# A change to a kernel

A Trainium2 kernel in raw Bass. Each change is traced through the code before it is run; then its result is given, and at the end why.

## The inputs

From the reference program:

~~~python
D_MODEL = 1024
BATCH = 1
SEQ = 256
DEPTH = 2
DA_HEADS = 4
DA_HEAD_DIM = 64
DA_V_DIM = 2 * DA_HEAD_DIM
ROPE_THETA = 500000.0
ROPE_ROT_DIM = DA_HEAD_DIM // 4
Q_BLOCK = 128
RET_HEADS = 4
RET_QK_DIM = 64
RET_V_DIM = 2 * RET_QK_DIM
RET_CHUNK = 128
RET_ROPE_THETA = 10000.0
DA_Q_W = DA_HEADS * 2 * DA_HEAD_DIM
DA_K_W = DA_HEADS * 2 * DA_HEAD_DIM
DA_V_W = DA_HEADS * DA_V_DIM
RET_Q_W = RET_HEADS * RET_QK_DIM
RET_K_W = RET_HEADS * RET_QK_DIM
RET_V_W = RET_HEADS * RET_V_DIM
RET_G_W = RET_V_W
GATE_W = 2 * D_MODEL
IN_W = DA_Q_W + DA_K_W + DA_V_W + RET_Q_W + RET_K_W + RET_V_W + RET_G_W + GATE_W
D_FF = 2816
N_EXPERTS = 8
TOP_K = 2
N_DENSE = (DEPTH + 1) // 2
N_MOE = DEPTH // 2
EPS = 1e-6
kernel_name = "hybrid_diffattn_retention_gated_moe"
_drawn_inputs = setup_inputs
def setup_inputs(seed: int = 0) -> dict:
    key = jax.random.key(seed)
    ks = jax.random.split(key, 24)
    f32 = jnp.float32
    def nrm(k, shape, fan_in):
        return jax.random.normal(k, shape, f32) * (fan_in ** -0.5)
    def gain(k, shape):
        return 1.0 + 0.05 * jax.random.normal(k, shape, f32)
    x = jax.random.normal(ks[0], (BATCH, SEQ, D_MODEL), f32)
    positions = jnp.broadcast_to(jnp.arange(SEQ, dtype=jnp.int32)[None, :], (BATCH, SEQ))
    return {
        "x": x,
        "positions": positions,
        "attn_norm": gain(ks[1], (DEPTH, D_MODEL)),
        "w_in": nrm(ks[2], (DEPTH, D_MODEL, IN_W), D_MODEL),
        "da_q_norm": gain(ks[3], (DEPTH, DA_HEAD_DIM)),
        "da_k_norm": gain(ks[4], (DEPTH, DA_HEAD_DIM)),
        "lam_q1": 0.1 * jax.random.normal(ks[5], (DEPTH, DA_HEAD_DIM), f32),
        "lam_k1": 0.1 * jax.random.normal(ks[6], (DEPTH, DA_HEAD_DIM), f32),
        "lam_q2": 0.1 * jax.random.normal(ks[7], (DEPTH, DA_HEAD_DIM), f32),
        "lam_k2": 0.1 * jax.random.normal(ks[8], (DEPTH, DA_HEAD_DIM), f32),
        "da_subln": gain(ks[9], (DEPTH, DA_V_DIM)),
        "w_proj_da": nrm(ks[10], (DEPTH, DA_V_W, D_MODEL), DA_V_W),
        "w_proj_ret": nrm(ks[11], (DEPTH, RET_V_W, D_MODEL), RET_V_W),
        "w_out": nrm(ks[12], (DEPTH, D_MODEL, D_MODEL), D_MODEL),
        "ffn_norm": gain(ks[13], (DEPTH, D_MODEL)),
        "dense_w1": nrm(ks[14], (N_DENSE, D_MODEL, D_FF), D_MODEL),
        "dense_w3": nrm(ks[15], (N_DENSE, D_MODEL, D_FF), D_MODEL),
        "dense_w2": nrm(ks[16], (N_DENSE, D_FF, D_MODEL), D_FF),
        "w_router": nrm(ks[17], (N_MOE, D_MODEL, N_EXPERTS), D_MODEL),
        "moe_w1": nrm(ks[18], (N_MOE, N_EXPERTS, D_MODEL, D_FF), D_MODEL),
        "moe_w3": nrm(ks[19], (N_MOE, N_EXPERTS, D_MODEL, D_FF), D_MODEL),
        "moe_w2": nrm(ks[20], (N_MOE, N_EXPERTS, D_FF, D_MODEL), D_FF),
    }
def setup_inputs(seed=0):
    import zlib
    import numpy as np
    out = dict(_drawn_inputs(seed))
    spreads = {}
    factors = {}
    for name, (base, spread) in spreads.items():
        noise = np.random.default_rng([zlib.crc32(name.encode()), seed]).standard_normal(out[name].shape)
        drawn = base * np.exp(spread * noise) if base else spread * noise
        out[name] = __import__('jax').numpy.asarray(drawn.astype(out[name].dtype))
    for name, factor in factors.items():
        out[name] = (out[name] * factor).astype(out[name].dtype)
    return out
~~~

## The kernel

This version passes the check below. Parts that the changes do not touch are left out, as marked.

~~~python
import math
from contextlib import ExitStack
import numpy as np
import concourse.bass as bass
from concourse import mybir
F32 = mybir.dt.float32
F32R = mybir.dt.float32r
I32 = mybir.dt.int32
U32 = mybir.dt.uint32
ALU = mybir.AluOpType
ACT = mybir.ActivationFunctionType
AX = mybir.AxisListType
P = 128
SEQ = 256
TT = SEQ // P
D = 1024
KC = D // P
# ... lines 18 to 23 left out
FF = 2816
FC = FF // P
E = 8
# ... lines 27 to 32 left out
UNIT = 2048
RAW, SPLIT = 6, 3
SLICES = FF // 256
IN_GROUPS = IN_W // 512
MIX_UNITS = 2 * IN_GROUPS + 4 + 4
FFN_UNITS = 2 * SLICES + FC // 2
WIDE = FF // 512
PIECES = WIDE + 1
MIX_BASE = [0, MIX_UNITS + FFN_UNITS]
DENSE_BASE = MIX_UNITS
MOE_BASE = MIX_BASE[1] + MIX_UNITS
OVER_BASE = MOE_BASE + E * FFN_UNITS
FEW = 64
SMALL = (2, 4, 6, 7)
BY_COUNT = {1: 0, 2: 6, 3: 1, 4: 5, 5: 2, 6: 4, 7: 3}
# ... lines 48 to 54 stand in the diff
def moe_orders():
    chain = [load for p in CHAIN for load in loads_of(p)]
    few = [load for p in SMALL for load in loads_of(p)]
    n_chain, n_few = (sum(count for _, _, count in loads) for loads in (chain, few))
    loaded, taken, done, n = [], [], 0, 0
# ... lines 60 to 72 left out
LOADS, TAKEN = moe_orders()
# ... lines 74 to 85 left out
Y_ZERO = E * P
# ... lines 87 to 89 left out
ZQK, ZV, ZR, ZRV, ZG = 0, 2048, 3072, 4096, 5120
SGA, SGB = 6144, 8192
# ... lines 92 to 95 left out
    at, out = 0, {}
# ... lines 97 to 126 left out
def build(nc, x, boot_d, positions, units_d, pairs_d, lasts_d, zeros_d, cols_d, rows_d, out):
    ctx = ExitStack()
    with ctx:
        def sb(name, shape, dt=F32):
            return ctx.enter_context(nc.sbuf_tensor(name, shape, dt))
        def sem(name):
            return ctx.enter_context(nc.semaphore(name))
# ... lines 134 to 146 left out
        sel = over("sel", 2 * TT * P)
        few_at = place[0]
        selT = over("selT", 2 * TT * P)
# ... lines 150 to 156 left out
        few_gT = over("few_gT", FC * FEW)[:, :].rearrange("p (c n) -> p c n", c=FC)
# ... lines 158 to 174 left out
        raw = sb("raw", [P, RAW, UNIT])
        wh_at = (nc.sbuf_base + 31) // 32 * 32
        wh = sb("wh", [P, SPLIT, UNIT], F32R)
        y_back_rows = nc.alloc_sbuf_tensor_at("y_back_rows", [P, D], F32, offset=wh_at)
        wl = sb("wl", [P, SPLIT, UNIT], F32R)
# ... lines 180 to 182 left out
        ys = nc.alloc_sbuf_tensor_at("ys", [P, TT, D], F32, offset=xt_at + 4 * 2 * KC * P)
# ... lines 184 to 191 left out
        y_d = nc.dram_tensor("y_rows", (Y_ZERO + 1, D), F32, kind="Internal").ap()
# ... lines 193 to 196 left out
        ident, mask, iota, before, fold, freq, g_sub, g_qk_t = (
            col(n) for n in ("ident", "mask", "iota", "before", "fold", "freq", "g_sub", "g_qk_t"))
# ... lines 199 to 237 left out
        comb = sb("comb", [P, TT, E])
# ... lines 239 to 252 left out
        ps = ctx.enter_context(nc.psum_tensor("ps", [P, 8, 512], F32))
# ... lines 254 to 263 left out
        lo_ready = sem("lo_ready")
        unit_used = sem("unit_used")
# ... lines 266 to 314 left out
        g_lo = sem("g_lo")
# ... lines 316 to 329 left out
        table_ready = sem("table_ready")
        sel_ready = sem("sel_ready")
        sel_tile = sem("sel_tile")
        gat = sem("gat")
        gat_hi = sem("gat_hi")
# ... lines 335 to 341 stand in the diff
        order_ready = sem("order_ready")
        y_back = [sem(f"y_back{r}") for r in range(4)]
        few_sig = sem("few_sig")
        few_half = sem("few_half")
# ... lines 346 to 348 left out
        few_lo = sem("few_lo")
        few_y = sem("few_y")
        few_sent = sem("few_sent")
# ... lines 352 to 356 left out
        few_sel_cp = sem("few_sel_cp")
        few_sum = [sem(f"few_sum{n}") for n in range(2)]
# ... lines 359 to 363 left out
        h_add = sem("h_add")
# ... lines 365 to 367 left out
        def l_no(p):
            return CHAIN.index(p) if isinstance(p, int) else p - len(SMALL)
# ... lines 370 to 373 left out
        def gate_places(p, s):
            bank = 6 * ((s + turn(p)) % 2)
            if s < WIDE:
                return ps[:, bank, :], ps[:, bank + 1, :], 512, slice(4 * s, 4 * s + 4)
            return ps[:, bank, 0:256], ps[:, bank, 256:512], 256, slice(4 * s, 4 * s + 2)
        def few_places(p, s):
            if s < WIDE:
                return ps[:, 2, 0:256], ps[:, 3, 0:256], 256
            return ps[:, 2, 0:P], ps[:, 2, P:2 * P], P
        def down_banks(p):
# ... lines 384 to 392 stand in the diff
            return few_no(p) * PIECES + s + 1
        def bank_free(p, s):
            return pieces_done(p, s) - 2 if s >= 2 else pieces_done(p, 0) - 1
        def boot(at, width):
            return boot_d[P * at:P * (at + width)].rearrange("(p n) -> p n", p=P)
        class Units:
# ... lines 399 to 405 left out
            def count(self, j):
                n = self.number(j)
                return self.at(used(n) if n < OVER_BASE else n + 1, self.per)
# ... lines 409 to 411 left out
            def splits(self, j):
                return self.at(self.split_no(j) + 1, self.per)
# ... lines 414 to 418 left out
            def split_slot(self, j):
                return self.split_no(j) % SPLIT
            def in_ring(self, j):
                return self.raw_slots == RAW and self.number(j) >= MOE_BASE
            def raw(self, j):
                n = self.number(j)
                if self.in_ring(j):
                    i, half = LOAD_OF[n]
                    return ring[i % RING][:, half * UNIT:(half + 1) * UNIT]
                return raw[:, n % self.raw_slots, :]
# ... lines 429 to 440 left out
        def load_unit(eng, U, j, of):
            m = U.number(j) - U.raw_slots
            if U.i is not None:
                eng.wait_ge(lo_ready, U.splits(j) - U.raw_slots)
            elif m >= 0:
                eng.wait_ge(lo_ready, SPLIT_NO[m] + 1)
            eng.dma_start(U.raw(j), of).then_inc(landed[U.number(j) % U.raw_slots], 16)
        def last_in(slots):
            return max(n for n in range(MOE_BASE) if n % RAW in slots)
        def load_ring(eng, i, e):
            p, j, count = LOADS[i]
            if i >= RING:
                q, first, n = LOADS[i - RING]
                m = NUMBER[q, first + n - 1]
                eng.wait_ge(*((unit_used, used(m)) if is_whole(m) else (lo_ready, SPLIT_NO[m] + 1)))
# ... lines 456 to 459 left out
            else:
                slots = {0: (0, 1), 2: (2, 3), 3: (4, 5)}[i]
                eng.wait_ge(lo_ready, SPLIT_NO[last_in(slots)] + 1)
            to = ring[i % RING]
            if count == 2:
                eng.dma_start(to, pairs_d[e * (FFN_UNITS // 2) + j // 2]).then_inc(loaded[i % RING], 16)
            else:
                eng.dma_start(to[:, 0:UNIT], lasts_d[e]).then_inc(loaded[i % RING], 16)
# ... lines 468 to 474 left out
        def split_hi(act, U, j):
            act.wait_ge(*U.landed(j))
            v = U.slot_free(j)
            if v is not None:
                act.wait_ge(unit_used, v)
            nc.scalar.activation(wh[:, U.split_slot(j), :], U.raw(j), ACT.Copy).then_inc(hi_ready, 1)
# ... lines 481 to 486 left out
        def split_lo(dve, U, j):
            dve.wait_ge(hi_ready, U.splits(j))
            v = U.slot_free(j)
            if v is not None:
                dve.wait_ge(unit_used, v)
            s = U.split_slot(j)
            nc.vector.tensor_tensor(wl[:, s, :], U.raw(j), wh[:, s, :].bitcast(F32),
                                    ALU.subtract).then_inc(lo_ready, 1)
        def product(o, xh, xl, bh, bl, start, stop):
            nc.tensor.matmul(o, xh, bh, start=start, stop=False)
            nc.tensor.matmul(o, xh, bl, start=False, stop=False)
            return nc.tensor.matmul(o, xl, bh, start=False, stop=stop)
# ... lines 499 to 519 left out
        def gemm_unit(pe, U, j, outs, xT, chunks, start, stop, between=None, first_tile=None):
# ... lines 521 to 540 left out
        tok = [slice(t * P, (t + 1) * P) for t in range(TT)]
        gT3 = [g[:, :].rearrange("p (c t n) -> p c t n", c=FC, t=TT) for g in (gT_h, gT_l)]
        moe_gT3 = [g[:, :].rearrange("p (c t n) -> p c t n", c=FC, t=1) for g in (moe_gT_h, moe_gT_l)]
# ... lines 544 to 550 left out
        def _(sp):
# ... lines 552 to 555 left out
            for n, (u, at, width) in enumerate(FIRST_PARTS):
                sp.dma_start(raw[:, u, at:at + width], boot(XT_PARTS[-1] + u * UNIT + at, width)).then_inc(first_part[n], 16)
# ... lines 558 to 586 left out
            with sp.If(n_over > 0):
                sp.wait_ge(unit_used, OVER_BASE)
                with sp.Fori(0, n_over) as k:
                    e = sp.value_load(otab[0:1, bass.ds(k + 8, 1)], min_val=0, max_val=E - 1)
                    U = Units(OVER_BASE, k, FFN_UNITS, SPLIT)
                    for u in range(FFN_UNITS):
                        if u < FFN_UNITS - 1:
                            of = pairs_d[e * (FFN_UNITS // 2) + u // 2][:, (u % 2) * UNIT:(u % 2 + 1) * UNIT]
                        else:
                            of = lasts_d[e]
                        load_unit(sp, U, u, of)
            out_v = out[0].rearrange("(t p) d -> p t d", p=P)
            sp.wait_ge(h_add, n_over * 4 + 6)
            sp.dma_start(out_v[:, :, 0:512], h[:, :, 0:512]).then_inc(stored, 16)
            sp.wait_ge(h_add, n_over * 4 + 7)
            sp.dma_start(out_v[:, 0, 512:D], h[:, 0, 512:D]).then_inc(stored, 16)
            sp.wait_ge(stored, 48)
        @block.gpsimd
        def _(pool):
# ... lines 606 to 610 left out
            def root(to, of):
                n_roots[0] += 1
                pool.wait_ge(ms_ready, n_roots[0])
                nc.gpsimd.tensor_tensor(to, of, nhalf[:, 0:of.shape[-1]], ALU.pow).then_inc(rs_ready, 1)
            for l in range(DEPTH):
# ... lines 616 to 637 left out
                if l == 0:
                    for e in range(1, E):
                        pool.dma_start(y_d[e * P:(e + 1) * P, :], zeros_d).then_inc(y_zero, 16)
            pool.wait_ge(unit_used, MIX_BASE[1] + MIX_UNITS)
            pool.dma_start(y_d[Y_ZERO:Y_ZERO + 1, :], zeros_d[0:1, :]).then_inc(y_sent, 16)
            def rows_in(d, n_rows, e):
                return d[0:n_rows, :].rearrange("(e r) d -> e r d", r=P)[e]
            def store_rows(p, e):
                pool.wait_ge(y_cp, 2 * l_no(p) + 2)
                pool.wait_ge(y_sent, 16 + 16 * l_no(p))
                pool.dma_start(rows_in(y_d, Y_ZERO, e), ys[:, 0, :]).then_inc(y_sent, 16)
            def few_store_rows(p, e):
# ... lines 650 to 658 stand in the diff
                           for p in range(1, E)]
            for p, j in IN_USE:
                if j == FFN_UNITS - 1 and p in CHAIN:
                    store_rows(p, order[p])
                elif j == FFN_UNITS - 1 and p != SMALL[-1]:
                    few_store_rows(p, order[p])
            pool.wait_ge(y_sent, 16 + 16 * len(CHAIN))
            pool.wait_ge(few_sent, 32 * (len(SMALL) - 1))
# ... lines 667 to 673 left out
        def _(act):
# ... lines 675 to 706 left out
            def mixers(l):
                U = Units(MIX_BASE[l])
                gain = g_attn[:, l, :]
                if l == 0:
                    first = mx(ZQK, KC)
# ... lines 712 to 735 left out
                def evac(g):
                    act.wait_ge(unit_used, U.count(2 * g + 1))
                    if g == 0:
                        act.wait_ge(rs_ready, ROOTS * l + 1)
                    for t in range(TT):
                        acc = ps[:, 2 * (g % 2) + t, :]
                        if g < 2:
                            to = mx(ZQK + t * 1024 + g * 512, 512)
                        elif g < 6:
                            to = mx((ZR, ZRV, ZG, ZV)[g - 2] + t * 512, 512)
                        else:
                            to = mx((SGA, SGB)[(g - 6) // 2] + t * 1024 + (g % 2) * 512, 512)
# ... lines 748 to 759 left out
                def exps(k):
                    act.wait_ge(nb_ready, 3 * l + k + 1)
                    for c in range(2):
                        for hd in ((0, 1), (2, 3), (0, 1, 2, 3))[k]:
                            t, n = (1, SEQ) if k < 2 else (0, P)
                            bank = (6, 6, 4)[k] + c
# ... lines 766 to 784 left out
                def yt(r):
                    act.wait_ge(yt_tr, 4 * l + r + 1)
                    c = 2 * (r % 2)
                    to = YR_h[:, c:c + 2].rearrange("p c t n -> p c (t n)") if r < 2 else two_chunks(0, c)
# ... lines 789 to 846 left out
            def h_copy(r):
                act.wait_ge(xt_tr, 8 + r + 1)
                nc.scalar.activation(XT_f[:, 2 * r:2 * r + 2, :], ps[:, 4 + r, :].rearrange("p (a n) -> p a n", a=2),
                                     ACT.Copy).then_inc(xf_act, 1)
            def half_squares(half, tiles=range(TT)):
                to = mx(ZQK, 2048).rearrange("p (t n) -> p t n", t=TT)
# ... lines 853 to 857 left out
            def dense():
                def sigm(j):
                    act.wait_ge(unit_used, Units(DENSE_BASE).count(2 * j + 1))
# ... lines 861 to 898 left out
            for t in range(TT):
                act.wait_ge(logit, t + 1)
                nc.scalar.activation(lgT[:, tok[t]], ps[:, 2 * t, 0:P], ACT.Copy).then_inc(lgt_cp, 1)
            half_squares(1, (1,))
            def gathered_hi(base):
                for n in range(2):
                    act.wait_ge(gat, base + n + 1)
                    nc.scalar.activation(XT_h[:, 4 * n:4 * n + 4, 0], ps[:, 6 + n, :].rearrange("p (c n) -> p c n", c=4),
                                         ACT.Copy).then_inc(gat_hi, 1)
# ... lines 908 to 910 left out
            def few_rows_whole(p):
                for n in range(2):
                    act.wait_ge(few_rows_tr, few_no(p) + n + 1)
                    nc.scalar.activation(few_X[:, 4 * n:4 * n + 4], ps[:, FEW_ROWS[n], :].rearrange("p (c a n) -> p c a n", c=4, a=2),
                                         ACT.Copy).then_inc(few_rows, 1)
            def rows_hi(p, n):
                act.wait_ge(xr_tr, 2 * (l_no(p) - 1) + n + 1)
                nc.scalar.activation(XT_h[:, 4 * n:4 * n + 4, 0],
                                     ps[:, rows_bank(p) + n, :].rearrange("p (c n) -> p c n", c=4),
                                     ACT.Copy).then_inc(xr_hi, 1)
            def sigm(p, U, j0, s):
                z, _, width, _ = gate_places(p, s)
                act.wait_ge(unit_used, U.count(j0 + 4 * s + 1))
                act.wait_ge(g_half, pieces_done(p, s) - 1)
                nc.scalar.activation(moe_sgm[:, 0:width], z, ACT.Sigmoid).then_inc(sig_done, 1)
            def hi(p, s):
                _, _, width, chunks = gate_places(p, s)
                act.wait_ge(g_tr, pieces_done(p, s))
# ... lines 929 to 931 left out
            def few_sigm(p, U, s):
                z, _, width = few_places(p, s)
                act.wait_ge(unit_used, U.count(4 * s + 1))
                if few_done(p, s) > 1:
                    act.wait_ge(few_half, few_done(p, s) - 1)
                nc.scalar.activation(few_sgm[:, 0:width], z, ACT.Sigmoid).then_inc(few_sig, 1)
            def few_copy(p, s):
                act.wait_ge(few_tr, few_done(p, s))
# ... lines 940 to 945 left out
            def few_unit(p, U, j):
# ... lines 947 to 952 left out
                if u == 0:
                    few_sigm(p, U, WIDE)
                    few_copy(p, WIDE - 1)
                if u == 1:
                    few_copy(p, WIDE)
                if u == 8 and few_no(p) % 2 == 1 and few_no(p) + 1 < len(SMALL):
# ... lines 959 to 972 stand in the diff
                if u < 0 and k == 2:
                    sigm(p, U, 0, s)
                if u < 0 and k == 3 and s >= 1:
                    hi(p, s - 1)
                if u == 0:
                    sigm(p, U, 0, WIDE)
                    hi(p, WIDE - 1)
# ... lines 980 to 985 left out
                if u == 6 and scatter is not None:
                    act.wait_ge(st_tr, scatter)
                    nc.scalar.activation(selT[:, 0:SEQ], ps[:, 6, 0:SEQ], ACT.Copy).then_inc(st_cp, 1)
                then = ahead_of(U, j)
                if then is not None and not (scatter is None and (p, j) == (0, 0)):
                    split_hi(act, *then)
                if u == SLICES - 1:
# ... lines 993 to 999 stand in the diff
            def late_expert(p, U, first, scatter):
                gathered_hi(first)
                for j in range(AHEAD):
                    split_hi(act, U, j)
                for j in range(FFN_UNITS):
                    large_unit(p, U, j, scatter)
# ... lines 1006 to 1019 left out
            act.wait_ge(h_add, n_over * 4 + 8)
            act.dma_start(out[0, P:SEQ, 512:D], h[:, 1, 512:D]).then_inc(stored, 16)
        @block.tensor
        def _(pe):
            def transpose(o, i):
                return nc.tensor.transpose(o, i, ident)
# ... lines 1026 to 1039 left out
            def mixers(l):
# ... lines 1041 to 1058 left out
                def ret_scores(hd):
                    part = slice((hd % 2) * HD, (hd % 2 + 1) * HD)
                    q, k = retT[part, hd // 2], retT[part, 2 + hd // 2]
                    bank = 4 + hd % 2
# ... lines 1063 to 1104 left out
                for n in range(2 * IN_GROUPS):
# ... lines 1106 to 1110 left out
                    outs = [(ps[:, 2 * (g % 2) + t, :], t) for t in range(TT)]
# ... lines 1112 to 1183 left out
                for u in range(4):
# ... lines 1185 to 1187 left out
                    outs = [(ps[:, 2 * n + t, :], t) for t in range(TT)]
# ... lines 1189 to 1191 left out
            def dense():
                U = Units(DENSE_BASE)
                def g_transposes(j):
                    pe.wait_ge(g_ready, j + 1)
                    if j >= 2:
                        pe.wait_ge(g_lo, j - 1)
# ... lines 1198 to 1203 left out
                for j in range(SLICES):
                    if j >= 2:
                        pe.wait_ge(g_ready, j - 1)
                    outs = [(ps[:, 2 * (j % 2) + t, :], t) for t in range(TT)]
# ... lines 1208 to 1217 left out
                for u in range(SLICES - 2):
                    pe.wait_ge(g_lo, u + 1)
# ... lines 1220 to 1222 left out
                pe.wait_ge(g_lo, SLICES)
                pe.wait_ge(lo_ready, U.splits(FFN_UNITS - 1))
                for n in range(2):
                    for u in (SLICES - 2, SLICES - 1):
                        s = U.split_slot(2 * SLICES + u)
                        for a in range(2):
                            b = slice(a * D + n * 512, a * D + (n + 1) * 512)
                            for banks, t in down_outs:
                                last = product(ps[:, banks[n], :], gT3[0][:, 2 * u + a, t], gT3[1][:, 2 * u + a, t],
                                               wh[:, s, b], wl[:, s, b], False, u == SLICES - 1 and a == 1)
                            if n == 1 and u == SLICES - 2 and a == 0:
                                norm_T(2, 0)
                        if n == 1:
# ... lines 1236 to 1254 stand in the diff
                for _ in range(WARM):
                    nc.tensor.matmul(ps[:, 7, 0:P], ones[:, :], ones[:, :], start=True, stop=True)
            warm_up()
            mixers(0)
            dense()
# ... lines 1260 to 1269 left out
            def keep_busy_wide():
                pe.wait_ge(lo_ready, SPLIT_NO[MOE_BASE] + 1)
# ... lines 1272 to 1295 left out
            for t in range(TT):
                pe.wait_ge(lgt_cp, t + 1)
                nc.tensor.matmul(ps[:, 2 * t + 1, 0:E], lgT[:, tok[t]], fold, start=True, stop=True).then_inc(logit, 1)
# ... lines 1299 to 1323 left out
            def gather_rows(p):
                pe.wait_ge(chain_sel, l_no(p))
# ... lines 1326 to 1349 left out
            def g_transposes(p, s):
                width = gate_places(p, s)[2]
                pe.wait_ge(g_ready, pieces_done(p, s))
                pe.wait_ge(g_lo, pieces_done(p, s) - 1)
                for a in range(width // P):
                    last = transpose(ps[:, TURNED, a * P:(a + 1) * P], moe_gbuf[:, a * P:(a + 1) * P])
                last.then_inc(g_tr, 1)
            def scatter(p, b, q, r):
                n, t = divmod(r, 2)
                if r == 0:
                    pe.wait_ge(st_cp, q)
                if t == 0:
                    pe.wait_ge(y_cp, 2 * l_no(p) + n + 1)
# ... lines 1363 to 1384 stand in the diff
                z1, z3, _, _ = gate_places(p, s)
                if k == 0:
                    pe.wait_ge(g_ready, bank_free(p, s))
                if s < WIDE:
                    gemm_unit(pe, U, j0 + j, [((z1, z3)[k // 2], b)], (XT_h, XT_l),
                              range(4 * (k % 2), 4 * (k % 2) + 4), k % 2 == 0, k % 2 == 1)
                else:
                    gemm_unit(pe, U, j0 + j, [(ps[:, 6 * ((s + turn(p)) % 2), :], b)], (XT_h, XT_l),
                              range(4 * k, 4 * k + 4), k == 0, k == 1)
            def large_unit(p, U, j, x_ready, scatter_at=None):
                u = j - 2 * SLICES
                if u < 0:
# ... lines 1397 to 1399 left out
                    if j == 4 and not (isinstance(p, int) and p == 0):
                        pe.wait_ge(y_cp, 2 * l_no(p))
# ... lines 1402 to 1405 left out
                if u == 2 and scatter_at is None and p != CHAIN[-1]:
                    gather_rows(CHAIN[l_no(p) + 1])
                if u == 5 and scatter_at is not None:
                    sel_transposes(p, 0, None)
                if scatter_at is not None and u >= SLICES - 2:
# ... lines 1411 to 1418 stand in the diff
                pe.wait_ge(few_ready, few_done(p, s))
                if few_done(p, s) > 1:
                    pe.wait_ge(few_lo, few_done(p, s) - 1)
                for a in range(few_places(p, s)[2] // P):
                    last = transpose(ps[:, FEW_TURNED, a * P:(a + 1) * P], few_gbuf[:, a * P:(a + 1) * P])
                last.then_inc(few_tr, 1)
            def few_halves(o, x, of, start, stop):
                for half in range(2):
                    at = slice(half * FEW, (half + 1) * FEW)
                    last = nc.tensor.matmul(o[at], x, of[half], start=start, stop=stop, tile_position=(0, half * FEW))
                return last
            def few_gate_unit(p, U, j):
# ... lines 1431 to 1434 left out
                if j == 2 and few_no(p) > 0:
                    pe.wait_ge(few_y, 2 * few_no(p))
                if s > 0 and k == 0:
                    pe.wait_ge(few_half, few_done(p, s - 1))
                if s > 0 and k == 2:
                    pe.wait_ge(few_ready, few_done(p, s - 1))
                pe.wait_ge(*U.landed(j))
                w = U.raw(j).rearrange("p (c n) -> p c n", c=4)
                for a in range(4):
                    c = 4 * (k % 2) + a
                    if s < WIDE:
                        o, of = (z1, z3)[k // 2], [w[:, a, half * width:(half + 1) * width] for half in range(2)]
                    else:
                        o = ps[:, 2, 0:2 * P].rearrange("p (z n) -> p z n", z=2)
                        by_matrix = w[:, a, :].rearrange("p (z h n) -> p z h n", z=2, h=2)
                        of = [by_matrix[:, :, half] for half in range(2)]
                    last = few_halves(o, few_X[:, c, few_no(p) % 2, :], of, c == 0, c == KC - 1)
# ... lines 1452 to 1463 stand in the diff
                u = j - 2 * SLICES
                if u < 0:
                    few_gate_unit(p, U, j)
                    if k == 1 and s >= 1:
                        few_transposes(p, s - 1)
                    return
                few_down_unit(p, U, u)
                if u == 0:
                    few_transposes(p, WIDE)
                if u == 6 and few_no(p) % 2 == 1 and few_no(p) + 1 < len(SMALL):
                    few_gather_rows(SMALL[few_no(p) + 1])
# ... lines 1475 to 1493 stand in the diff
                    few_gather_rows(SMALL[0])
                if p in SMALL:
                    few_unit(p, units_of(p), j)
                else:
                    large_unit(p, units_of(p), j, (xr_lo, 2 * l_no(p) - 1) if p else (gat_lo, 1))
# ... lines 1499 to 1501 left out
            with pe.If(n_over > 0):
                with pe.Fori(0, n_over) as k:
                    pe.wait_ge(h_add, k * 4 + 8)
# ... lines 1505 to 1509 left out
        def _(dve):
# ... lines 1511 to 1515 left out
            tt, ts, stt = nc.vector.tensor_tensor, nc.vector.tensor_scalar, nc.vector.scalar_tensor_tensor
# ... lines 1517 to 1576 left out
            def norm_factors(n):
                dve.wait_ge(sq_done, 2 * n + 2)
                ts(ssq[:, 0:TT], ssq[:, 0:TT], 1.0 / D, EPS, ALU.mult, ALU.add).then_inc(ms_ready, 1)
# ... lines 1580 to 1602 left out
            def mixers(l):
                U = Units(MIX_BASE[l])
                gain = g_attn[:, l, :]
                if l == 0:
                    first = mx(ZQK, KC)
# ... lines 1608 to 1629 left out
                def decay_scores(hd):
                    dve.wait_ge(ret_s, 4 * l + hd + 1)
                    bank = 4 + hd % 2
# ... lines 1633 to 1869 left out
            for t in range(TT):
                dve.wait_ge(logit, 3 + t)
                of = ps[:, 2 * t + 1, 0:E]
# ... lines 1873 to 1914 left out
            def expert_order():
# ... lines 1916 to 1919 left out
                key = load[:, 1, 1:E]
# ... lines 1921 to 1995 left out
            def gate(p, s):
                z, _, width, _ = gate_places(p, s)
                dve.wait_ge(sig_done, pieces_done(p, s))
                dve.wait_ge(g_tr, pieces_done(p, s) - 1)
                tt(moe_gbuf[:, 0:width], z, moe_sgm[:, 0:width], ALU.mult).then_inc(g_half, 1)
            def up(p, U, j0, s):
                _, v, width, _ = gate_places(p, s)
                dve.wait_ge(unit_used, U.count(j0 + min(4 * s + 3, 2 * SLICES - 1)))
                dve.wait_ge(g_half, pieces_done(p, s))
                tt(moe_gbuf[:, 0:width], v, moe_gbuf[:, 0:width], ALU.mult).then_inc(g_ready, 1)
            def lo(p, s):
                _, _, width, chunks = gate_places(p, s)
                dve.wait_ge(g_hi, pieces_done(p, s))
                tt(moe_gT3[1][:, chunks, 0], ps[:, TURNED, 0:width].rearrange("p (a n) -> p a n", n=P),
                   moe_gT3[0][:, chunks, 0].bitcast(F32), ALU.subtract).then_inc(g_lo, 1)
            def rows_lo(p, n):
                dve.wait_ge(xr_hi, 2 * (l_no(p) - 1) + n + 1)
                tt(XT_l[:, 4 * n:4 * n + 4, 0], ps[:, rows_bank(p) + n, :].rearrange("p (c n) -> p c n", c=4),
                   XT_h[:, 4 * n:4 * n + 4, 0].bitcast(F32), ALU.subtract).then_inc(xr_lo, 1)
            def add_rows(r):
                t, a = divmod(r, 2)
                dve.wait_ge(y_back[r], 16)
                if a == 1:
                    dve.wait_ge(h_add, r)
                stt(h[:, t, :], back[r][:, 0:D], tw[:, 1 + a, t:t + 1], h[:, t, :], ALU.mult, ALU.add)\
                    .then_inc(h_add, 1)
            def add_back(q, e, r):
                n, t = divmod(r, 2)
                dve.wait_ge(sc_done, q * 4 + (r - 3))
                dve.wait_ge(h_add, q * 4 + 4)
                v = h[:, t, n * 512:(n + 1) * 512]
                stt(v, ps[:, 4 + r, :], comb[:, t, bass.ds(e, 1)], v, ALU.mult, ALU.add).then_inc(h_add, 1)
            def few_gate(p, s):
                z, _, width = few_places(p, s)
                dve.wait_ge(few_sig, few_done(p, s))
                if few_done(p, s) > 1:
                    dve.wait_ge(few_tr, few_done(p, s) - 1)
                tt(few_gbuf[:, 0:width], z, few_sgm[:, 0:width], ALU.mult).then_inc(few_half, 1)
            def few_up(p, U, s):
                _, v, width = few_places(p, s)
                dve.wait_ge(unit_used, U.count(min(4 * s + 3, 2 * SLICES - 1)))
                dve.wait_ge(few_half, few_done(p, s))
                tt(few_gbuf[:, 0:width], v, few_gbuf[:, 0:width], ALU.mult).then_inc(few_ready, 1)
            def few_copy(p, s):
                dve.wait_ge(few_hi, few_done(p, s))
# ... lines 2041 to 2045 left out
                ins.then_inc(few_lo, 1)
            def few_unit(p, U, j):
# ... lines 2048 to 2059 left out
                if u == 1:
                    few_copy(p, WIDE)
                if u == 3 and few_no(p) % 2 == 1 and few_no(p) + 1 < len(SMALL):
                    few_select(SMALL[few_no(p) + 1:few_no(p) + 3])
                if u == 2 and p == SMALL[-1]:
                    few_select_last()
            def few_add(r):
# ... lines 2067 to 2074 stand in the diff
                first = isinstance(p, int) and p == 0
                if u < 0 and k == 0 and s >= 1:
                    up(p, U, 0, s - 1)
                if u < 0 and k == 2:
                    gate(p, s)
# ... lines 2080 to 2113 left out
            few_last = None
            for p, j in IN_USE:
                if p in SMALL:
                    if (p, j) == (SMALL[-1], 0):
                        dve.wait_ge(order_ready, 1)
                        few_last = dve.value_load(otab[0:1, 1 + BY_COUNT[p]:2 + BY_COUNT[p]], min_val=1, max_val=MIDDLE)
# ... lines 2120 to 2134 left out
def unit_order(inp):
# ... lines 2136 to 2138 left out
    def unit(chunks):
        order.append(np.stack(chunks, 1).reshape(P, 4 * 512))
# ... lines 2141 to 2153 left out
    def ffn(w1, w3, w2, wide):
        w1, w3, w2 = rows_by_chunk(w1), rows_by_chunk(w3), rows_by_chunk(w2)
        for s in range(wide):
            for w in (w1, w3):
                for half in range(2):
                    unit([w[half * 4 + c][:, s * 512:(s + 1) * 512] for c in range(4)])
        for j in range(2 * wide, SLICES):
# ... lines 2161 to 2168 stand in the diff
    for e in range(E):
        ffn(inp["moe_w1"][0][e], inp["moe_w3"][0][e], inp["moe_w2"][0][e], WIDE)
    assert len(order) == OVER_BASE
    return np.stack(order)
def packed(inp):
# ... lines 2174 to 2215 left out
~~~

## The check

Each version is built for the chip and then run in the instruction-level simulator with its race detector on. The run must end, and the outputs must be finite and agree with the reference within bounds. A version can fail by a data race, a semaphore race, a deadlock, NaN or inf, wrong values, a read of memory that it has not written, or a refusal by the build. The simulator fills memory that was never written with NaN and refuses most reads of bytes that still belong to an earlier tile. The race detector takes semaphore waits and drains, with what follows from them, as order. Queue order serves between TensorE's matmuls and transposes, except in the row-tile case below; on another engine it does not order a compute instruction's write after an earlier compute instruction's read, whatever the distance. It also counts as data races, when nothing orders them, two engines on one PSUM bank and 32-partition quadrant, reads included; two matmuls from different row tiles of one tiling mode into one bank and quadrant; and two Pool instructions in which different Q7 cores both read or both write the same 16 partitions, the cores being counted from each operand's start partition. A wait on an engine's compute instruction covers its earlier compute instructions. Most reads of SBUF or PSUM bytes last written under another tensor's name are refused, padding included.

## Change 1, to the kernel above

~~~diff
--- before.py
+++ after.py
@@ -48,7 +48,7 @@
 MIDDLE = E - 1
 LARGE = MIDDLE - len(SMALL)
 CHAIN = tuple(p for p in range(E) if p not in SMALL)
-FEW_FROM, FEW_ALONE = 6, 12
+FEW_FROM, FEW_ALONE = 6, 16
 RING = 5
 def loads_of(p):
     return [(p, j, min(2, FFN_UNITS - j)) for j in range(0, FFN_UNITS, 2)]
@@ -335,7 +335,6 @@
         gat_lo = sem("gat_lo")
         st_tr = sem("st_tr")
         st_cp = sem("st_cp")
-        y_first = sem("y_first")
         y_cp = sem("y_cp")
         y_sent = sem("y_sent")
         yidx_ready = sem("yidx_ready")
@@ -384,9 +383,11 @@
             return (6, 7) if turn(p) else (0, 1)
         def rows_bank(p):
             return down_banks(p)[0]
-        TURNED, FEW_TURNED, FEW_DOWN = 4, 5, 3
+        TURNED, FEW_TURNED = 4, 5
         FEW_ROWS = (2, 5)
-        FEW_SUMS = (0, 1, 6, 7)
+        FEW_SUMS = ((0, 6), (2, 4))
+        def few_down_banks(p):
+            return (3, TURNED) if p == SMALL[-1] else (3, 3)
         def pieces_done(p, s):
             return SLICES + l_no(p) * PIECES + s + 1
         def few_done(p, s):
@@ -650,9 +651,10 @@
                 pool.wait_ge(few_y, 2 * few_no(p) + 2)
                 if few_no(p) > 0:
                     pool.wait_ge(few_sent, 32 * few_no(p))
-                for n in range(2):
-                    pool.dma_start(rows_in(y_d, Y_ZERO, e)[0:FEW, n * 512:(n + 1) * 512],
-                                   ys[n * FEW:(n + 1) * FEW, 1, 0:512]).then_inc(few_sent, 16)
+                for half in range(2):
+                    to = rows_in(y_d, Y_ZERO, e)[0:FEW, :].rearrange("r (n h d) -> r h n d", n=2, h=2)[:, half]
+                    of = ys[half * FEW:(half + 1) * FEW, 1, 0:512].rearrange("p (n d) -> p n d", n=2)
+                    pool.dma_start(to, of).then_inc(few_sent, 16)
             pool.wait_ge(y_zero, 16 * MIDDLE)
             pool.wait_ge(order_ready, 1)
             order = [0] + [pool.value_load(otab[0:1, 1 + BY_COUNT[p]:2 + BY_COUNT[p]], min_val=1, max_val=MIDDLE)
@@ -959,14 +961,14 @@
                     few_rows_whole(SMALL[few_no(p) + 1])
                 if u == 6 and p == SMALL[-1]:
                     act.wait_ge(few_sel_tr, 1)
-                    nc.scalar.activation(selT[:, 0:SEQ], ps[:, TURNED, 0:SEQ], ACT.Copy).then_inc(few_sel_cp, 1)
+                    nc.scalar.activation(selT[:, 0:SEQ], ps[:, FEW_ROWS[0], 0:SEQ], ACT.Copy).then_inc(few_sel_cp, 1)
                 if u == SLICES - 1:
                     if few_no(p) > 0:
                         act.wait_ge(few_sent, 32 * few_no(p))
-                    act.wait_ge(unit_used, U.count(j))
                     for n in range(2):
+                        act.wait_ge(unit_used, U.count(j - 1 + n if p == SMALL[-1] else j))
                         at = slice(256 * n, 256 * n + 256)
-                        nc.scalar.activation(ys[:, 1, at], ps[:, FEW_DOWN, at], ACT.Copy).then_inc(few_y, 1)
+                        nc.scalar.activation(ys[:, 1, at], ps[:, few_down_banks(p)[n], at], ACT.Copy).then_inc(few_y, 1)
             def large_unit(p, U, j, scatter=None):
                 s, k = divmod(j, 4)
                 u = j - 2 * SLICES
@@ -993,7 +995,7 @@
                     if isinstance(p, int) and p > 0:
                         act.wait_ge(y_sent, 16 + 16 * l_no(p))
                     banks = down_banks(p)
-                    act.wait_ge(y_first, l_no(p) + 1)
+                    act.wait_ge(unit_used, U.count(j - 1))
                     nc.scalar.activation(ys[:, 0, 0:512], ps[:, banks[0], :], ACT.Copy).then_inc(y_cp, 1)
                     act.wait_ge(unit_used, U.count(j))
                     nc.scalar.activation(ys[:, 0, 512:D], ps[:, banks[1], :], ACT.Copy).then_inc(y_cp, 1)
@@ -1236,19 +1238,22 @@
                             last.then_inc(unit_used, 1)
                     if n == 0:
                         last.then_inc(down_half, 1)
-            def down_unit(pe, U, j, outs, gT, u, halves=None):
+            def down_unit(pe, U, j, outs, gT, u):
                 pe.wait_ge(lo_ready, U.splits(j))
                 s = U.split_slot(j)
-                steps = [(a, n) for a in range(2) for n in range(2)]
-                if halves is not None:
-                    steps.sort(key=lambda step: step[1])
-                for a, n in steps:
-                    b = slice(a * D + n * 512, a * D + (n + 1) * 512)
-                    for banks, t in outs:
-                        last = product(ps[:, banks[n], :], gT[0][:, 2 * u + a, t], gT[1][:, 2 * u + a, t],
-                                       wh[:, s, b], wl[:, s, b], u == 0 and a == 0, u == SLICES - 1 and a == 1)
-                    if halves is not None and (a, n) == (1, 0):
-                        last.then_inc(halves, 1)
+                for a in range(2):
+                    for n in range(2):
+                        b = slice(a * D + n * 512, a * D + (n + 1) * 512)
+                        for banks, t in outs:
+                            last = product(ps[:, banks[n], :], gT[0][:, 2 * u + a, t], gT[1][:, 2 * u + a, t],
+                                           wh[:, s, b], wl[:, s, b], u == 0 and a == 0, u == SLICES - 1 and a == 1)
+                last.then_inc(unit_used, 1)
+            def down_half_unit(pe, U, j, banks, gT, n):
+                pe.wait_ge(lo_ready, U.splits(j))
+                s = U.split_slot(j)
+                for a in range(4):
+                    c, b = FC - 4 + a, slice(a * 512, (a + 1) * 512)
+                    last = product(ps[:, banks[n], :], gT[0][:, c, 0], gT[1][:, c, 0], wh[:, s, b], wl[:, s, b], False, a == 3)
                 last.then_inc(unit_used, 1)
             def warm_up():
                 pe.wait_ge(pool_const, 2)
@@ -1363,22 +1368,10 @@
                 nc.tensor.matmul(ps[:, 4 + r, :], selT[:, b * SEQ + t * P:b * SEQ + (t + 1) * P],
                                  ys[:, b, n * 512:(n + 1) * 512], start=True, stop=True).then_inc(sc_done, 1)
             def last_units(p, b, U, j0, q):
+                pe.wait_ge(g_lo, pieces_done(p, WIDE))
                 for n in range(2):
-                    for u in (SLICES - 2, SLICES - 1):
-                        if n == 0:
-                            pe.wait_ge(g_lo, pieces_done(p, u // 2))
-                        pe.wait_ge(lo_ready, U.splits(j0 + u))
-                        s = U.split_slot(j0 + u)
-                        for a in range(2):
-                            at = slice(a * D + n * 512, a * D + (n + 1) * 512)
-                            last = product(ps[:, down_banks(p)[n], :], moe_gT3[0][:, 2 * u + a, 0], moe_gT3[1][:, 2 * u + a, 0],
-                                           wh[:, s, at], wl[:, s, at], False, u == SLICES - 1 and a == 1)
-                        if n == 1:
-                            last.then_inc(unit_used, 1)
-                            scatter(p, b, q, u - (SLICES - 2))
-                    if n == 0:
-                        last.then_inc(y_first, 1)
-                for r in range(2, 4):
+                    down_half_unit(pe, U, j0 + SLICES - 2 + n, down_banks(p), moe_gT3, n)
+                for r in range(4):
                     scatter(p, b, q, r)
             def gate_unit(p, b, U, j, j0=0):
                 s, k = divmod(j, 4)
@@ -1411,8 +1404,12 @@
                     if u == SLICES - 2:
                         last_units(p, 0, U, 2 * SLICES, scatter_at)
                     return
+                if u >= SLICES - 2:
+                    pe.wait_ge(g_lo, pieces_done(p, WIDE))
+                    down_half_unit(pe, U, j, down_banks(p), moe_gT3, u - (SLICES - 2))
+                    return
                 pe.wait_ge(g_lo, pieces_done(p, u // 2))
-                down_unit(pe, U, j, [(down_banks(p), 0)], moe_gT3, u, y_first if u == SLICES - 1 else None)
+                down_unit(pe, U, j, [(down_banks(p), 0)], moe_gT3, u)
                 if u == 0:
                     g_transposes(p, WIDE)
             def few_transposes(p, s):
@@ -1452,12 +1449,28 @@
                 last.then_inc(unit_used, 1)
             def few_down_unit(p, U, u):
                 j = 2 * SLICES + u
-                pe.wait_ge(few_lo, few_done(p, u // 2))
+                n = u - (SLICES - 2)
+                pe.wait_ge(few_lo, few_done(p, u // 2 if n < 0 else WIDE))
                 pe.wait_ge(*U.landed(j))
-                w = U.raw(j).rearrange("p (a n d) -> p a n d", a=2, n=2)
-                for a in range(2):
-                    last = few_halves(ps[:, FEW_DOWN, :], few_gT[:, 2 * u + a, :], [w[:, a, n] for n in range(2)],
-                                      u == 0 and a == 0, u == SLICES - 1 and a == 1)
+                banks = few_down_banks(p)
+                if u == 0 and p == SMALL[-1]:
+                    pe.wait_ge(y_cp, 2 * len(CHAIN))
+                if n < 0:
+                    w = U.raw(j).rearrange("p (a n h d) -> p a h n d", a=2, n=2, h=2)
+                    for a in range(2):
+                        x, first = few_gT[:, 2 * u + a, :], u == 0 and a == 0
+                        if banks[0] == banks[1]:
+                            o = ps[:, banks[0], :].rearrange("p (n d) -> p n d", n=2)
+                            last = few_halves(o, x, [w[:, a, half] for half in range(2)], first, False)
+                        else:
+                            for m in range(2):
+                                o = ps[:, banks[m], m * 256:(m + 1) * 256]
+                                last = few_halves(o, x, [w[:, a, half, m] for half in range(2)], first, False)
+                else:
+                    w = U.raw(j).rearrange("p (a h d) -> p a h d", a=4, h=2)
+                    for a in range(4):
+                        last = few_halves(ps[:, banks[n], n * 256:(n + 1) * 256], few_gT[:, FC - 4 + a, :],
+                                          [w[:, a, half] for half in range(2)], False, a == 3 and (n == 1 or banks[0] != banks[1]))
                 last.then_inc(unit_used, 1)
             def few_unit(p, U, j):
                 s, k = divmod(j, 4)
@@ -1475,19 +1488,21 @@
                 if u == 5 and p == SMALL[-1]:
                     pe.wait_ge(few_sel, len(SMALL) // 2 + 1)
                     for t in range(TT):
-                        last = transpose(ps[:, TURNED, tok[t]], sel[:, t * SEQ:t * SEQ + P])
+                        last = transpose(ps[:, FEW_ROWS[0], tok[t]], sel[:, t * SEQ:t * SEQ + P])
                     last.then_inc(few_sel_tr, 1)
                 if u == SLICES - 1 and p == SMALL[-1]:
                     few_scatter()
             def few_scatter():
                 pe.wait_ge(few_sel_cp, 1)
                 pe.wait_ge(y_cp, 2 * len(CHAIN))
-                pe.wait_ge(few_y, 2 * len(SMALL))
-                for t in range(TT):
-                    for n in range(2):
-                        at = slice(n * FEW, (n + 1) * FEW)
-                        nc.tensor.matmul(ps[:, FEW_SUMS[2 * n + t], :], selT[at, tok[t]], ys[at, 1, 0:512],
-                                         start=True, stop=True).then_inc(few_sum[n], 1)
+                for n in range(2):
+                    pe.wait_ge(few_y, 2 * len(SMALL) - 1 + n)
+                    for t in range(TT):
+                        for half in range(2):
+                            at = slice(half * FEW, (half + 1) * FEW)
+                            last = nc.tensor.matmul(ps[:, FEW_SUMS[n][t] + half, n * 256:(n + 1) * 256], selT[at, tok[t]],
+                                                    ys[at, 1, n * 256:(n + 1) * 256], start=True, stop=True)
+                        last.then_inc(few_sum[n], 1)
             gather(1)
             for p, j in IN_USE:
                 if (p, j) == (0, FEW_FROM - 2):
@@ -2067,8 +2082,9 @@
                 n, t = divmod(r, 2)
                 dve.wait_ge(few_sum[n], t + 1)
                 dve.wait_ge(h_add, 4)
-                v = h[:, t, n * 512:(n + 1) * 512]
-                stt(v, ps[:, FEW_SUMS[r], :], comb[:, t, bass.ds(few_last, 1)], v, ALU.mult, ALU.add).then_inc(h_add, 1)
+                v = h[:, t, n * 512:(n + 1) * 512].rearrange("p (h d) -> p h d", h=2)
+                bank = FEW_SUMS[n][t]
+                stt(v, ps[:, bank:bank + 2, n * 256:(n + 1) * 256], comb[:, t, bass.ds(few_last, 1)], v, ALU.mult, ALU.add).then_inc(h_add, 1)
             def large_unit(p, U, j, scatter_at=None):
                 s, k = divmod(j, 4)
                 u = j - 2 * SLICES
@@ -2161,8 +2177,11 @@
             at = slice(j * 256, (j + 1) * 256)
             for half in range(2):
                 unit([np.concatenate([w1[half * 4 + c][:, at], w3[half * 4 + c][:, at]], 1) for c in range(4)])
-        for c in range(0, FC, 2):
+        for c in range(0, FC - 4 if wide else FC, 2):
             unit([w2[c][:, 0:512], w2[c][:, 512:D], w2[c + 1][:, 0:512], w2[c + 1][:, 512:D]])
+        if wide:
+            for n in range(2):
+                unit([w2[c][:, n * 512:(n + 1) * 512] for c in range(FC - 4, FC)])
     mixer(0)
     ffn(inp["dense_w1"][0], inp["dense_w3"][0], inp["dense_w2"][0], 0)
     mixer(1)
~~~

### Trace

1. The diff, hunk by hunk.
 - `FEW_ALONE` 12 to 16: the unit order.
 - Semaphore `y_first` removed.
 - `FEW_DOWN` gives way to `few_down_banks`: (3, 4) for p=7, else (3, 3). `FEW_SUMS` now names bank pairs.
 - `few_store_rows`: two DMAs of shape [64, 2, 256].
 - ACT few: the sel copy moves from bank 4 to bank 2, and the ys copies get per-half waits. ACT large: waits on `unit_used`.
 - PE: `down_unit` simplified, `down_half_unit` added, and `last_units`, `large_unit`, `few_down_unit` and `few_scatter` rewritten.
 - DVE `few_add`: two-bank reads.
 - Host: the last two MoE w2 units are relaid by column half.

2. Host layout. FC=22 and SLICES=11, so `range(0, FC - 4 if wide else FC, 2)` gives c=0,2,..,16: nine units. The two new ones make 11, so FFN_UNITS=33 and `len(order) == OVER_BASE` hold. Dense passes `wide` 0 and keeps the old form. Unit 31 (u=9) holds columns 0:512 of chunks 18..21, and unit 32 holds columns 512:1024. `down_half_unit` reads `c = FC - 4 + a` = 18..21 with `slice(a * 512, (a + 1) * 512)`, into `banks[n]`. These agree.

3. Large accumulation. u=0 starts both banks through `down_unit` (`u == 0 and a == 0`, each n). u=1..8 add. Its `u == SLICES - 1` stop serves dense only, because MoE leaves at u>=9. u=9 adds to banks[0] with start False, stopping at a=3; u=10 does the same to banks[1]. Is chunk 21 ready at u=9? `g_lo` is waited to `pieces_done(p, WIDE)`, and pieces 4 and 5 cover chunks 16..21. That needs `g_transposes(p, WIDE)`, issued at u=0. ACT issues `hi(p, WIDE - 1)` at u=0; the calls `hi(p, WIDE)` and DVE `lo(p, WIDE)` are in left-out lines. The wait formerly met at u=10 now falls at u=9; nothing printed makes that lo depend on unit 31.

4. Large evacuation. ACT at j=32 waits `U.count(j - 1)`, which is unit 31's `unit_used`, then copies banks[0]. PE may be in unit 32 by then, writing banks[1] only: a different bank, so no PSUM conflict. banks[1] follows `U.count(j)`. `down_half_unit` increments `unit_used` once per unit, so both counts are reached. The ahead-split before these waits needs only its unit landed and earlier split slots. Every printed user of `y_first` is changed.

5. Overflow. `last_units` issues units 31 and 32 at u=9 and then scatter r=0..3; u=10 returns. Before, both slots were held into the second pass; now each unit is released in turn. Scatter r=0 waits `y_cp` for n=0, and r=2 for n=1. ACT's copies need only `unit_used`, so no cycle forms. Bank 4 is free because g_lo covers WIDE.

6. Few layout. An ordinary w2 unit views as `"p (a n h d) -> p a h n d"`, so `w[:, a, half]` is [128, 2, 256] with columns n*512+half*256+d. Output partitions half*64.. of bank 3 take [64, 2, 256]. The last units view as `(a h d)` and write columns n*256:(n+1)*256, the same mapping. The DMA views y_d rows as `r (n h d) -> r h n d` and picks `half`: [64, 2, 256] against ys [64, 2, 256]. All 1024 columns are covered, `few_sent` still grows by 32, and the last dim is contiguous.

7. Few written bits. For p=2,4,6, u=0 a=0 starts both column groups of bank 3 in one matmul per half; half 0 touches quadrants 0-1, half 1 quadrants 2-3. Does one half clear the other? The Trainium skill's PSUM page puts the zero region at bank times the quadrants written, so no. Later writes use start False onto set bits. For p=7 bank 3 columns 0:256 and bank 4 columns 256:512 each get one start per half. Columns 0:256 of bank 3 for p=2,4,6 never see stop=True. The PSUM page says last_mm behaves as 0x0 and that a synchronised read in mid-group is allowed, so data is right; how the builder treats it is not printed.

8. Bank 4 for p=7. It is TURNED for the chain. PE waits `y_cp >= 2 * len(CHAIN)` = 8 at u=0. The last chain expert's copies follow its unit 32, before which PE waited for g_lo of WIDE, so both ACT's and DVE's reads of bank 4 are finished. Can the wait hang? Only if a chain unit comes after p=7's j=22 in IN_USE. `moe_orders` is partly left out; raising FEW_ALONE gives the last few expert a longer solitary tail, and its 11 down units fit within either value if it counts units or loads. ACT reaches its y_cp copies in the same IN_USE order, so the wait is reachable.

9. Bank 2 for sel at u=5. Its former data is p=7's piece WIDE, read by few_sigm, few_gate and few_up. `few_transposes(p, WIDE)` at u=0 waited `few_ready` for that piece, and few_ready follows all three. No further few gather follows p=7. ACT copies at u=6 after `few_sel_tr`.

10. p=7 evacuation. ACT waits `U.count(31)`, copies bank 3 columns 0:256, then `U.count(32)`, then bank 4 columns 256:512. During the first copy PE writes bank 4, so no collision. For the others both copies wait for `U.count(32)`, necessary since n=1 shares bank 3.

11. Scatter. PE waits `few_y` 7 for n=0 and 8 for n=1; three earlier experts give 6, so 7 is the first copy. Matmuls have K=64 at partitions 0 or 64: row tiles. Do two row tiles share a bank? n=0: t=0 banks 0/1, t=1 banks 6/7. n=1: banks 2/3, then 4/5. Half chooses the bank, so never. Earlier users: 0,1,6,7 are freed by y_cp; 2 by `few_sel_cp`; 3 and 4 by few_y 8; 5 by the `few_lo` wait to WIDE at unit 31. The row-tile change is also ordered against earlier writes by those waits.

12. `few_sum[n]` increments on half 1 only. Is half 0 covered? By the check's rule a wait on an engine's compute instruction covers its earlier compute instructions, and the tensor engine page says matmuls complete in program order across row tiles. The counts still reach t+1.

13. `few_add` reads `ps[:, bank:bank + 2, n * 256:(n + 1) * 256]`, [128, 2, 256], against h viewed `p (h d)`. Column n*512+half*256+d matches step 6. It is one PSUM input with an SBUF second input and a pointer scalar, legal. While DVE reads 0/1, PE writes 6/7, then 2..5: disjoint. h_add still gains one per r, and the late expert waits for 8, after all these reads. selT rows must serve both halves with the same selection; the old code also used half n of selT for the same 64 rows, so the selection is already duplicated.

14. Weighing. No fault is found. The riskiest access is p=7's accumulation in bank 4, closed by `pe.wait_ge(y_cp, 2 * len(CHAIN))` with the earlier g_lo wait; next is the row-tiled scatter, closed by `FEW_SUMS[n][t] + half`. The residue is the left-out order code under `FEW_ALONE = 16`, and the unclosed stop flag of step 7. The forecast is a pass.

Verdict before the run: it passes the check (chance of passing: 80 in 100).

### Result

The version passed the check. It also gave the right result on a Trainium2 chip.

## Why change 1 passed

A near version failed with a data race:

~~~text
PsumBankConflict: PSUM bank conflict (core 0): PE WRITE(ps) and the earlier PE WRITE(ps) both use PSUM bank 0, partitions 0-31, and nothing orders them: the earlier instruction is PE instruction #5264 and engine PE is only synchronized with PE instructions through #5255. PSUM collision: two Tensor Engine matmuls from different row tiles (stationary operands at SBUF partitions 0 and 64, tiling mode 64x128) write the same PSUM bank quadrant (partitions 0-127 and 0-127) without ordering. The PE array runs different row tiles of one tiling mode concurrently; on trn2 this is NRT error 1004 (PSUM_COLLISION) at 4 or more fp32 columns per matmul and silently wrong sums at 1-2 columns.
[cut]
~~~

From that version to this one (the hunks that bear on the fault; 2 others are left out):

~~~diff
--- before.py
+++ after.py
@@ -386,7 +386,7 @@
         TURNED, FEW_TURNED = 4, 5
         FEW_ROWS = (2, 5)
-        FEW_SUMS = (0, 1, 6, 7)
+        FEW_SUMS = ((0, 6), (2, 4))
         def few_down_banks(p):
-            return (3, 6) if p == SMALL[-1] else (3, 3)
+            return (3, TURNED) if p == SMALL[-1] else (3, 3)
         def pieces_done(p, s):
             return SLICES + l_no(p) * PIECES + s + 1
@@ -1501,5 +1501,5 @@
                         for half in range(2):
                             at = slice(half * FEW, (half + 1) * FEW)
-                            last = nc.tensor.matmul(ps[:, FEW_SUMS[2 * n + t], half * 256:(half + 1) * 256], selT[at, tok[t]],
+                            last = nc.tensor.matmul(ps[:, FEW_SUMS[n][t] + half, n * 256:(n + 1) * 256], selT[at, tok[t]],
                                                     ys[at, 1, n * 256:(n + 1) * 256], start=True, stop=True)
                         last.then_inc(few_sum[n], 1)
@@ -2083,6 +2083,7 @@
                 dve.wait_ge(few_sum[n], t + 1)
                 dve.wait_ge(h_add, 4)
-                v = h[:, t, n * 512:(n + 1) * 512]
-                stt(v, ps[:, FEW_SUMS[r], :], comb[:, t, bass.ds(few_last, 1)], v, ALU.mult, ALU.add).then_inc(h_add, 1)
+                v = h[:, t, n * 512:(n + 1) * 512].rearrange("p (h d) -> p h d", h=2)
+                bank = FEW_SUMS[n][t]
+                stt(v, ps[:, bank:bank + 2, n * 256:(n + 1) * 256], comb[:, t, bass.ds(few_last, 1)], v, ALU.mult, ALU.add).then_inc(h_add, 1)
             def large_unit(p, U, j, scatter_at=None):
                 s, k = divmod(j, 4)
~~~

The change lays each 512-column half of a few expert's output across both partition halves of `ys`, so the result of one (n, t) now needs partitions 0 to 63 and 64 to 127. In `few_scatter` the two matmuls of one (n, t) take `selT[at, tok[t]]` from those two partition ranges, which makes them different row tiles. Tensor queue order does not serve between row tiles of one tiling mode that write one bank and quadrant.

What keeps it right is `ps[:, FEW_SUMS[n][t] + half, n * 256:(n + 1) * 256]` with `FEW_SUMS = ((0, 6), (2, 4))`: the half picks the bank, so the eight matmuls land in eight different banks.

The near version wrote `ps[:, FEW_SUMS[2 * n + t], half * 256:(half + 1) * 256]` with `(0, 1, 6, 7)`. Both halves shared one bank at disjoint columns. Its message says exactly this: stationary operands at partitions 0 and 64, tiling mode 64x128, bank 0, so the pair is the two halves of n=0, t=0. The rule stands in the message and in the Trainium skill's PSUM page, which reports error 1004 for it.

Before the change each of the four `few_sum` matmuls had its own bank, so no two row tiles shared one.

With n=0 now writing bank 6 after only `few_y` 7, p=7's second down bank moves from 6 to `TURNED`, and the turned `sel` stands in bank 2.

The trace in hindsight. The forecast was right. Step 11 decided it: "Half chooses the bank, so never", with banks 0/1, 6/7, 2/3 and 4/5, recounts correctly. Its "3 and 4 by few_y 8" holds too, since n=1 waits for 8 before it writes either bank. Step 3 is false in saying that the `u == SLICES - 1` stop of `down_unit` "serves dense only": dense's loop is `for u in range(SLICES - 2)` and its last two units call `product` directly, so no printed path reaches that stop. In step 8 only the second of the last chain expert's copies follows unit 32; the first follows unit 31, as step 4 says, and the wait for 8 covers both. Steps 3 and 8 rested on left-out lines: the `lo(p, WIDE)` call and `moe_orders`. The result settles those doubts and step 7's doubt about columns that never see a stop: the build and simulator accepted them, and the chip's result was right.

To carry over. When two matmuls of one tiling mode have stationary operands that start at SBUF partitions 0 and 64, check that the two outputs lie in different PSUM banks or quadrants or are ordered by a wait or an explicit drain; disjoint columns of one bank and quadrant do not suffice.
